# A change to a kernel

A Trainium2 kernel in raw Bass. Each change is traced through the code before it is run; then its result is given, and at the end why.

## The inputs

From the reference program:

~~~python
D_MODEL = 1024
BATCH = 1
SEQ = 512
DEPTH = 1
HEAD_DIM = 64
FOX_HEADS = 8
NSA_HEADS = 8
NSA_KV_HEADS = 2
CMP_BLOCK = 32
CMP_STRIDE = 16
CMP_HIDDEN = 256
SLC_BLOCK = 64
SLC_TOPK = 16
WINDOW = 512
Q_BLOCK = 128
N_GROUPS = 4
EXPERTS_PER_GROUP = 4
N_EXPERTS = N_GROUPS * EXPERTS_PER_GROUP
TOP_K_IN_GROUP = 2
D_EXPERT = 512
RMS_EPS = 1e-6
NEG_INF = -1e30
FORCE_SCORE = 1e4
FOX_W = FOX_HEADS * HEAD_DIM
NSA_W = NSA_HEADS * HEAD_DIM
NSA_KV_W = NSA_KV_HEADS * HEAD_DIM
IN_COLS = (FOX_W, FOX_W, FOX_W, FOX_HEADS,
           NSA_W, NSA_KV_W, NSA_KV_W, NSA_KV_W, NSA_KV_W, NSA_KV_W, NSA_KV_W, 3 * NSA_HEADS,
           D_MODEL, D_MODEL)
D_IN = sum(IN_COLS)
A_HEADS = 8
A_HEAD_DIM = 64
A_WIDTH = A_HEADS * A_HEAD_DIM
DECAY_LORA = 64
ICLR_LORA = 64
DECAY_SCALE = 0.6065306597
GN_EPS = 64e-5
B_HEADS = 8
QK_NOPE_DIM = 64
QK_ROPE_DIM = 32
V_HEAD_DIM = 64
Q_LORA_RANK = 256
KV_LORA_RANK = 128
B_WIDTH = B_HEADS * V_HEAD_DIM
ROPE_THETA = 10000.0
NORM_EPS = 1e-6
def setup_inputs(seed=0):
    out = dict(first_inputs(seed))
    for name, value in second_inputs(seed + 1).items():
        if name != "x":
            out[name + "_2"] = value
    return out
def setup_inputs(seed=0):
    import zlib
    import numpy as np
    out = dict(_drawn_inputs(seed))
    spreads = {}
    factors = {'fox_q_g': 6.794,
     'fox_k_g': 3.632,
     'nsa_q_g': 7.496,
     'nsa_k_g': 5.155,
     'b_router': 8.0,
     'b_gate_2': 23.002,
     'k_k_2': 47.704,
     'gn_bias_2': 57.281,
     'g_q_2': 8.0,
     'g_kv_2': 6.847,
     'w0_2': 3.307,
     'w_decay_up_2': 5.807,
     'w_iclr_up_2': 2.775,
     'k_a_2': 8.0,
     'gn_gain_2': 8.0}
    for name, (base, spread) in spreads.items():
        noise = np.random.default_rng([zlib.crc32(name.encode()), seed]).standard_normal(out[name].shape)
        drawn = base * np.exp(spread * noise) if base else spread * noise
        out[name] = __import__('jax').numpy.asarray(drawn.astype(out[name].dtype))
    for name, factor in factors.items():
        out[name] = (out[name] * factor).astype(out[name].dtype)
    return out
~~~

## The kernel

This version passes the check below. Parts that the changes do not touch are left out, as marked.

~~~python
from contextlib import ExitStack
import numpy as np
import concourse.bass as bass
from concourse import mybir
F32 = mybir.dt.float32
BF16 = mybir.dt.bfloat16
U32 = mybir.dt.uint32
I32 = mybir.dt.int32
ALU = mybir.AluOpType
ACT = mybir.ActivationFunctionType
AX = mybir.AxisListType
EPS = 1e-6
# ... lines 13 to 55 left out
    def wait_ge(self, sem, n):
        if self.seen.get(sem.name, 0) < n:
            self.eng.wait_ge(sem, n)
            self.seen[sem.name] = n
    def after(self):
        if self.n:
            self.eng.wait_ge(self.own, self.n)
    def chain(self, f):
        self.after()
        self.n += 1
        return f().then_inc(self.own, 1)
    def count(self, ins):
        self.n += 1
        ins.then_inc(self.own, 1)
# ... lines 70 to 72 left out
        self.at = {r: 0 for r in rings}
        self.uses = [0] * len(banks)
        self.table = {}
    def take(self, pe, ring, key):
        b = self.rings[ring][self.at[ring] % len(self.rings[ring])]
        self.at[ring] += 1
        assert key not in self.table, key
        self.uses[b] += 1
        self.table[key] = (b, self.uses[b])
        if self.uses[b] > 1:
            pe.wait_ge(self.sfree[b], self.uses[b] - 1)
        return self.banks[b]
    def ap(self, key):
        return self.banks[self.table[key][0]]
    def full(self, key):
        return self.sfull[self.table[key][0]]
    def free(self, key):
        return self.sfree[self.table[key][0]]
    def filled(self, key):
        b, u = self.table[key]
        return self.sfull[b], u
    def drained(self, key):
        b, u = self.table[key]
        return self.sfree[b], u
class Weights:
    def __init__(self, slots, sems):
        self.slots, self.sems, self.count = slots, sems, [0] * len(slots)
        self.table, self.before, self.held, self.ends, self.n = {}, {}, {}, {}, 0
# ... lines 101 to 104 left out
        self.before[name], self.held[s] = self.held.get(s), name
        v = self.slots[s][:, 0:k * cols].rearrange("p (k n) -> p k n", n=cols)
        self.table[name] = (s, v, self.count[s])
    def ap(self, name):
        return self.table[name][1]
    def sem(self, name):
        return self.sems[self.table[name][0]]
# ... lines 112 to 119 left out
        self.sem, self.n = sem, 0
# ... lines 121 to 123 left out
def weave(first, second, take=1, of=1):
    a, b = True, True
    n = 0
    while a or b:
        if a:
            a = next(first, None) is not None
        n += 1
        if b and (n * take % of < take or not a):
            b = next(second, None) is not None
# ... lines 133 to 139 left out
    for _ in steps(items, *stages):
        pass
def after_steps(n, g):
    for _ in range(n):
# ... lines 144 to 146 left out
    def __init__(self, t, n, at=0):
        self.t, self.n, self.at = t, n, at
    def take(self, *shape):
        k = int(np.prod(shape))
        assert self.at + k <= self.n, (self.at, k, self.n)
        v = self.t[:, self.at:self.at + k]
        self.at += k
        if len(shape) == 2:
            v = v.rearrange("p (a b) -> p a b", b=shape[1])
        if len(shape) == 3:
            v = v.rearrange("p (a b c) -> p a b c", b=shape[1], c=shape[2])
        return v
# ... lines 159 to 162 left out
def flat(ap):
    return ap.rearrange("p a b -> p (a b)")
def wcols(w, c0, n, rows=1024):
    return w[0:rows, c0:c0 + n].rearrange("(k p) n -> p k n", p=128)
def build(nc, a, coff, out, xs_dram, ys_dram):
    with ExitStack() as ctx:
        sem = lambda name: ctx.enter_context(nc.semaphore(name))
        pt, vt, st, gt = nc.tensor, nc.vector, nc.scalar, nc.gpsimd
        pe = Eng(nc.tensor, sem("tensor_own"))
        ve = Eng(nc.vector, sem("vector_own"))
        ac = Eng(nc.scalar, sem("scalar_own"))
        po = Eng(nc.gpsimd, sem("gpsimd_own"))
        sy = Eng(nc.sync, sem("sync_own"))
        ncst = sum(v[1] for v in coff.values())
        sb = lambda name, shape, dt=F32: ctx.enter_context(nc.sbuf_tensor(name, shape, dt))
        cst = sb("cst", [128, ncst])
        C = {k: cst[:, o:o + n] for k, (o, n) in coff.items()}
        ident = C["ident"]
# ... lines 181 to 193 left out
        SM = sb("SM", [128, 1024])
        ARN = 29050
        AR = sb("AR", [128, ARN])
        banks = [ctx.enter_context(nc.psum_tensor(f"pb{i}", [128, 512], F32))[:, :] for i in range(8)]
        P = Psum(banks, {"S": (0, 1, 2), "T": (3, 4, 5), "O": (6, 7)},
                 [sem(f"bank{i}_full") for i in range(8)], [sem(f"bank{i}_free") for i in range(8)])
# ... lines 200 to 205 left out
        s_square = sem("squares_ready")
# ... lines 207 to 256 left out
        s_keep = sem("rows_kept")
# ... lines 258 to 265 left out
        s_feat = sem("features_ready")
        s_sig2 = sem("sigmoids2_ready")
        s_ob = sem("gated_heads_ready")
# ... lines 269 to 283 left out
        s_inv = sem("inverse_rows_ready")
# ... lines 285 to 291 stand in the diff
        s_added = sem("expert_rows_added")
        s_mix2 = sem("mixed_rows2_ready")
        s_fin = sem("final_rows_loaded")
# ... lines 295 to 300 left out
        ALLT = range(4)
        mm = pt.matmul
        bar = {"n": 0}
        part = {}
        def barrier(e):
            e.eng.drain().then_inc(s_bar, 1)
            part[e.own.name] = part.get(e.own.name, 0) + 1
            e.wait_ge(s_bar, 4 * part[e.own.name])
# ... lines 309 to 317 left out
        def rstd_ac(m, y):
            ac.wait_ge(*mean_h.nxt())
            ac.chain(lambda: st.activation(y, m, ACT.Ln))
            ac.after()
            st.activation(y, y, ACT.Exp, scale=-0.5).then_inc(s_root, 1)
# ... lines 323 to 420 left out
            vt.tensor_copy(identb[:, :], C["ident"])
            vt.tensor_scalar(nidentb[:, :], C["ident"], -1.0, None, ALU.mult)
            vt.tensor_copy(causb[:, :], C["causal"])
            ve.wait_ge(*P.filled("columns"))
            vt.tensor_copy(PT[:, 8:96], P.ap("columns")[:, 8:96]).then_inc(P.free("columns"), 1)
# ... lines 426 to 640 left out
        def turn4_pe(key, src, n, ring="T"):
            s = P.take(pe, ring, key)
            for j in range(n):
                r = pt.transpose(s[:, j * 128:(j + 1) * 128], src[:, j * 128:(j + 1) * 128], ident)
            r.then_inc(P.full(key), 1)
        def turn4_ac(key, dst, t, n):
            ac.wait_ge(*P.filled(key))
            st.activation(dst[:, 0:n, t * 128:(t + 1) * 128], P.ap(key)[:, 0:n * 128].rearrange(
                "p (k q) -> p k q", q=128), ACT.Copy).then_inc(P.free(key), 1)
# ... lines 650 to 1189 left out
        sums = left_sums + right_sums
# ... lines 1191 to 1279 left out
        small.at = smark
# ... lines 1281 to 1827 left out
        count = {}
# ... lines 1829 to 1855 left out
        base2 = ar.at
# ... lines 1857 to 2063 left out
        small2 = Place(SM, 992)
# ... lines 2065 to 2090 left out
        rT, kaT, vT, cumT, aT, beT, alT = (ar.take(4, 512) for _ in range(7))
# ... lines 2092 to 2103 left out
        dmid, dend, drow = small2.take(4, 16), small2.take(4, 16), small2.take(4, 16)
# ... lines 2105 to 2109 left out
        feat_at = {n: i for i, n in enumerate(feat_order)}
        feat_to = {12: wa}
# ... lines 2112 to 2117 stand in the diff
            po.after()
            gt.memset(res.rearrange("p (c q) -> p c q", q=32)[:, :, 0:1], 0.0).then_inc(s_z, 1)
        def feature_pe(name, c0, n):
            pe.wait_ge(*W.loaded(name))
            s = P.take(pe, "S", ("feat", n))
# ... lines 2123 to 2141 left out
        def features_pe():
# ... lines 2143 to 2176 left out
            def first_gate(t):
# ... lines 2178 to 2183 stand in the diff
            key_scale(0)
# ... lines 2185 to 2194 left out
            key_scale(3)
# ... lines 2196 to 2203 stand in the diff
            for n in range(2):
# ... lines 2205 to 2217 left out
            def exponents(n):
                c_ = scs[n % 2]
# ... lines 2220 to 2242 left out
            first_gate(1)
# ... lines 2244 to 2249 stand in the diff
            st.activation(oA, oA, ACT.Silu).then_inc(s_za, 1)
        def features_ve():
# ... lines 2252 to 2254 left out
            for n in range(4):
                feature_ve(4 + n)
                ve.wait_ge(s_feat, feat_at[4 + n] + 1)
                vt.tensor_scalar(alT[:, n, :], kaT[:, n, :], PT[:, 45 + n:46 + n], None, ALU.mult).then_inc(s_key, 1)
# ... lines 2259 to 2269 left out
            def chain(n):
                kn, be, k_, r_, cm_ = alT[:, n, :], beT[:, n, :], kaT[:, n, :], rT[:, n, :], cumT[:, n, :]
                b, c_ = bufs[n % 2], scs[n % 2]
                c4 = c_.rearrange("p (c q) -> p c q", q=32)
                ve.wait_ge(s_key, n + 1)
                ve.wait_ge(*P.filled(("key_scale", n)))
                vt.tensor_tensor(kn, P.ap(("key_scale", n)), kn, ALU.mult).then_inc(P.free(("key_scale", n)), 1)
                for j in range(2):
                    ve.wait_ge(*P.drained(("lora", n, j)))
                ve.wait_ge(*P.drained(("key_scale", n)))
                ve.chain(lambda: vt.tensor_tensor(be, kn, aT[:, n, :], ALU.mult))
                if n > 1:
                    ve.wait_ge(*P.filled(("dia", n - 2)))
                ve.chain(lambda: vt.tensor_scalar(b, aT[:, n, :], 1.0, PT[:, 49 + n:50 + n], ALU.subtract, ALU.mult))
                ve.chain(lambda: vt.scalar_tensor_tensor(out=k_, in0=b, scalar=1.0, in1=k_, op0=ALU.add, op1=ALU.mult))
                ve.wait_ge(s_feat, feat_at[n] + 1)
                ve.after()
                vt.tensor_tensor(b, r_, k_, ALU.mult).then_inc(s_rk, 1)
                ve.wait_ge(s_z, 5)
                ve.chain(lambda: vt.tensor_tensor_scan(c_, res, cm_, 0.0, ALU.mult, ALU.add))
                ve.chain(lambda: vt.tensor_copy(dmid[:, n, :], c4[:, :, 15]))
                ve.chain(lambda: vt.tensor_tensor(c4, c4, bc(dmid[:, n, :], 32), ALU.subtract))
                ve.after()
                vt.tensor_tensor(aT[:, n, :], c_, cm_, ALU.subtract).then_inc(s_dec, 1)
            def apply(n):
                c_ = scs[n % 2]
# ... lines 2296 to 2299 left out
                vt.scalar_tensor_tensor(out=alT[:, n, :], in0=alT[:, n, :], scalar=-1.0, in1=aT[:, n, :],
                                        op0=ALU.mult, op1=ALU.mult)
# ... lines 2302 to 2308 stand in the diff
            feature_ve(2)
# ... lines 2310 to 2316 left out
            apply(2)
# ... lines 2318 to 2326 stand in the diff
        RBt, AKRK = xp.take(8, 128), xp.take(8, 64)
        beTM, kaTM = xp.take(512), xp.take(512)
        alP = xp.take(4, 128)
        vp = Place(flat(vT), 2048)
        Lc, TTc = vp.take(4, 256), vp.take(4, 256)
        Qt = flat(Lc)[:, 0:512].rearrange("p (n q) -> p n q", q=128)
        cp = Place(flat(cumT), 2048)
        Lp, Tp = cp.take(32, 32), cp.take(32, 32)
        Zt = flat(Lp).rearrange("p (h n) -> p h n", n=128)
        Mt = flat(Tp).rearrange("p (i n k) -> p i n k", n=4, k=64)
# ... lines 2337 to 2343 stand in the diff
        gnb = obp.take(1024)
        bgr = [obp.take(512) for _ in range(2)]
        mx = Place(AR, ARN, tail_at).take(4, 1024)
        oAT = oBT
# ... lines 2348 to 2371 stand in the diff
            for c in range(2):
                gt.dma_start(bgr[c], bgate[:, 1024 + 512 * c:1536 + 512 * c].to_broadcast([128, 512])).then_inc(
                    s_bg[c], 16)
        def chunk_bias_po(c):
            po.wait_ge(*P.drained(("g2", 1, c, 3)))
            gt.dma_start(bgr[c], bgate[:, 512 * c:512 * c + 512].to_broadcast([128, 512])).then_inc(s_bg[c], 16)
        def inverse_sy():
            for hp in range(2):
                sy.wait_ge(*P.drained(("L", hp)))
            nc.sync.dma_start(Ld.rearrange("(t p) f -> p t f", p=128), Lc).then_inc(s_ld, 16)
# ... lines 2382 to 2384 left out
        def inverse_po():
            po.wait_ge(s_inv, 31)
            for h in range(8):
                gt.dma_start(blocks_of(Td, h), Tp[16 * h:16 * h + 16]).then_inc(s_td, 16)
# ... lines 2389 to 2396 stand in the diff
                    tm = tmpT[:, 0:t * t].rearrange("p (j s) -> p j s", s=t)
                    if t > 1:
                        ve.wait_ge(s_inv, t - 1)
                    ve.chain(lambda: vt.tensor_tensor(tm, Tp[:, 0:t, 0:t], mid(Lp[:, t, 0:t], t), ALU.mult))
                    ve.after()
                    vt.reduce_sum(Tp[:, 0:t, t], tm, AX.X).then_inc(s_inv, 1)
                yield 1
# ... lines 2404 to 2421 stand in the diff
                for j, (l, x) in enumerate(((beTM, Zt), (kaTM, vTM))):
                    for n, hp in heads2:
                        for i in group:
                            q, h = slice(32 * i, 32 * i + 32), 2 * n + hp
# ... lines 2426 to 2430 left out
            for t in ALLT:
# ... lines 2432 to 2439 left out
                for n in range(4):
                    for i in range(4):
                        for j, x in enumerate((alT, rT)):
                            for hp in range(2):
                                k0, c0 = 128 * t + 32 * i, 64 * n + 32 * j
# ... lines 2445 to 2456 left out
                pe.wait_ge(s_alp, t + 1)
# ... lines 2458 to 2461 left out
                for hp in range(2):
                    pe.wait_ge(*P.drained(("akrk", t, hp)))
                s = P.take(pe, "T", ("akv", t))
                for h in range(8):
                    for i in range(4):
                        q = slice(32 * i, 32 * i + 32)
                        r = mm(s[q, 64 * h:64 * h + 64], AKRK[q, h, 0:32], vTM[q, t, 64 * h:64 * h + 64],
# ... lines 2469 to 2474 stand in the diff
                for g in range(2):
                    s = P.take(pe, "T", ("z", t, g))
                    for h in range(4 * g, 4 * g + 4):
                        for i in range(4):
                            q = slice(32 * i, 32 * i + 32)
# ... lines 2480 to 2493 left out
                for group in ((0, 1, 2), (3,)):
                    s = {i: P.take(pe, "T", ("m", t, i)) for i in group}
                    for n, hp in heads2:
                        for i in group:
                            q, h = slice(32 * i, 32 * i + 32), 2 * n + hp
                            r = mm(s[i][64 * hp:64 * hp + 64, 64 * n:64 * n + 64], Zt[q, h, 0:64],
                                   beTM[q, 64 * h:64 * h + 64], start=True, stop=True)
                            if (n, hp) == (3, 1):
                                r.then_inc(P.full(("m", t, i)), 1)
                yield 1
                pe.wait_ge(*P.drained(("ka", t)))
                y = P.take(pe, "S", ("y", t))
                for l, x, w_ in ((RBt, Zt, 0), (AKRK, vTM, 1)):
                    for h in range(8):
                        for i in range(4):
                            q = slice(32 * i, 32 * i + 32)
                            lhs = l[q, h, 32:64] if w_ else l[q, h, q]
                            rhs = x[q, t, 64 * h:64 * h + 64] if w_ else x[q, h, 64:128]
                            r = mm(y[q, 64 * h:64 * h + 64], lhs, rhs, start=w_ == 0 and h == 0, stop=True,
                                   skip_group_check=True)
# ... lines 2514 to 2545 stand in the diff
                if t in (1, 2):
# ... lines 2547 to 2549 left out
                gt.tensor_tensor(alP.rearrange("p n (i q) -> p n i q", q=32),
                                 alT[:, :, cs].rearrange("p n (i q) -> p n i q", q=32), bc(d4, 32),
                                 ALU.mult).then_inc(s_alp, 1)
                if t == 0:
                    inverse_po()
                    po.wait_ge(s_tt, 16)
                if t > 0:
                    po.wait_ge(*P.filled(("y", t - 1)))
                    po.wait_ge(*P.filled(("r", 4 * t - 1)))
                gt.tensor_tensor(Qt.rearrange("p n (i q) -> p n i q", q=32),
                                 rT[:, :, cs].rearrange("p n (i q) -> p n i q", q=32), bc(d4, 32),
                                 ALU.mult).then_inc(s_pre, 1)
                for i in range(4):
# ... lines 2563 to 2575 stand in the diff
                    if t > 0:
                        ac.wait_ge(*P.filled(("r", 4 * t - 1)))
                    st.copy(d_, P.ap((nm_, t))).then_inc(P.free((nm_, t)), 1)
# ... lines 2579 to 2583 left out
                st.copy(Bt[:, :, 0:64], v8(P.ap(("al", t)))).then_inc(P.free(("al", t)), 1)
# ... lines 2585 to 2590 stand in the diff
                for g in range(2):
                    ac.wait_ge(*P.filled(("z", t, g)))
                    st.copy(Zt[:, 4 * g:4 * g + 4, :],
                            P.ap(("z", t, g)).rearrange("p (h n) -> p h n", n=128)).then_inc(P.free(("z", t, g)), 1)
                yield 1
                yield 1
# ... lines 2597 to 2602 stand in the diff
                            ac.wait_ge(s_out2, t)
# ... lines 2604 to 2615 stand in the diff
                both_tables()
                rstd_ac(m8, y8)
# ... lines 2618 to 2625 stand in the diff
                    ve.wait_ge(*P.filled(("akrk", t, hp)))
                    if t > 0:
                        ve.wait_ge(*P.filled(("y", t - 1)))
                    vt.tensor_tensor(AKRK.rearrange("p (n two) t -> p n two t", two=2)[:, :, hp, :],
                                     P.ap(("akrk", t, hp))[:, 0:256].rearrange("p (n t) -> p n t", t=64),
                                     mid(C["mask32"], 4), ALU.mult).then_inc(P.free(("akrk", t, hp)), 1)
                for hp in range(2):
                    ve.wait_ge(*P.filled(("rb", t, hp)))
                    vt.tensor_tensor(RBt.rearrange("p (n two) t -> p n two t", two=2)[:, :, hp, :],
                                     P.ap(("rb", t, hp)).rearrange("p (n t) -> p n t", t=128),
# ... lines 2636 to 2641 stand in the diff
                vt.tensor_tensor(Qt, P.ap(("q", t)).rearrange("p (n q) -> p n q", q=128), Qt, ALU.add).then_inc(
                    P.free(("q", t)), 1)
                for i in range(4):
                    ve.wait_ge(s_pre, 5 * t + 2 + i)
                    ve.wait_ge(*P.filled(("m", t, i)))
                    vt.tensor_tensor(Mt[:, i], P.ap(("m", t, i))[:, 0:256].rearrange("p (n k) -> p n k", k=64),
                                     Mt[:, i], ALU.add).then_inc(P.free(("m", t, i)), 1)
                yield 1
                yield 1
                for i in range(4):
                    yield 1
                y = v8(YB)
                ve.wait_ge(*P.drained(("y", t)))
                ve.chain(lambda: vt.reduce_sum(mu8, y, AX.X))
                ve.chain(lambda: vt.tensor_scalar(mu8, mu8, 1.0 / 64, None, ALU.mult))
                ve.after()
                vt.tensor_tensor(y, y, bc(mu8, 64), ALU.subtract).then_inc(s_yc, 1)
# ... lines 2659 to 2670 left out
                vt.tensor_tensor(oA[:, t, :], oA[:, t, :], YB, ALU.mult).then_inc(s_out2, 1)
                ended[t] = True
                yield 1
        def gate_pe(br, c, t):
            pe.wait_ge(*W.loaded(("gate2", c, br)))
            s = P.take(pe, "O", ("g2", br, c, t))
            for k in range(8):
# ... lines 2678 to 2681 left out
                if k % 2:
# ... lines 2683 to 2688 stand in the diff
                if k == 3:
                    r.then_inc(P.full(("u2", br, c, t)), 1)
# ... lines 2691 to 2696 stand in the diff
                    yield from gate_pe(1, c, t)
                    yield from up_pe(1, c, t, oBT, W.ap(("up2", c, 1)), ("up2", c, 1))
            for t in ALLT:
                for c in range(2):
# ... lines 2701 to 2706 stand in the diff
                pe.wait_ge(*P.drained(("oAt", t)))
                for c in range(2):
                    yield from up_pe(0, c, t, oAT, W.ap("up2a")[:, :, 512 * c:512 * c + 512], "up2a")
# ... lines 2710 to 2721 left out
        def dense_ac(ended):
            for c in range(2):
                for t in ALLT:
                    yield from gate_ac(1, c, t)
                    yield 1
                    yield 1
            for t in ALLT:
                for c in range(2):
# ... lines 2730 to 2735 stand in the diff
                    yield 1
                    yield 1
# ... lines 2738 to 2746 left out
        def up_ve(br, c, t):
# ... lines 2748 to 2754 left out
            else:
# ... lines 2756 to 2760 left out
                vt.tensor_tensor(m, m, yb1, ALU.add).then_inc(s_mix2, 1)
            yield 1
        def dense_ve(ended):
            for c in range(2):
                for t in ALLT:
                    yield from gate_ve(1, c, t)
                    yield from up_ve(1, c, t)
            for t in ALLT:
                for c in range(2):
# ... lines 2770 to 2824 stand in the diff
                nc.sync.dma_start(outv[:, t, :], yo[:, t, :]).then_inc(s_out, 16)
            sy.wait_ge(s_out, 64)
        def tensor_first():
# ... lines 2828 to 2832 left out
            barrier(pe)
# ... lines 2834 to 2919 left out
        def tensor_second():
# ... lines 2921 to 2966 stand in the diff
            nc.sync.dma_start(g3, a["g_pre_2"].unsqueeze(0).to_broadcast([128, 1024])).then_inc(s_g3, 16)
# ... lines 2968 to 3029 left out
~~~

## The check

Each version is built for the chip and then run in the instruction-level simulator with its race detector on. The run must end, and the outputs must be finite and agree with the reference within bounds. A version can fail by a data race, a semaphore race, a deadlock, NaN or inf, wrong values, a read of memory that it has not written, or a refusal by the build. The simulator fills memory that was never written with NaN and refuses most reads of bytes that still belong to an earlier tile.

## Change 1, to the kernel above

~~~diff
--- before.py
+++ after.py
@@ -285,7 +285,8 @@
         s_td = sem("inverses_stored")
         s_tt = sem("inverses_loaded")
         s_alp = sem("decayed_keys_ready")
-        s_rz = sem("states_cleared")
+        s_app = sem("decays_applied")
+        s_drow = sem("block_decays_ready")
         s_pre = sem("decayed_receptances_ready")
         s_yc = sem("centred_rows_ready")
         s_out2 = sem("branch_rows_ready")
@@ -2112,6 +2113,7 @@
         for n in range(4):
             feat_to[n], feat_to[4 + n], feat_to[8 + n] = rT[:, n, :], kaT[:, n, :], vT[:, n, :]
         def rwkv_zero_po():
+            po.wait_ge(s_ob, 4)
             gt.memset(raw[0][:, 0:1], 0.0).then_inc(s_z, 1)
             gt.memset(raw[1][:, 0:1], 0.0).then_inc(s_z, 1)
             po.chain(lambda: gt.memset(res, 1.0))
@@ -2178,6 +2180,24 @@
                 pe.wait_ge(*W.loaded("z_a"))
                 proj_pe(("za", t), "S", HT, t, 8, W.ap("z_a"), 0, 512)
                 W.last("z_a", ("za", t))
+            def turn_v(n):
+                pe.wait_ge(s_feat, feat_at[8 + n] + 1)
+                s = P.take(pe, "T", ("vt", n))
+                for t in ALLT:
+                    r = pt.transpose(s[:, t * 128:(t + 1) * 128], vT[:, n, t * 128:(t + 1) * 128], ident)
+                r.then_inc(P.full(("vt", n)), 1)
+            def block_products():
+                pe.wait_ge(s_app, 4)
+                s = [P.take(pe, "T", ("L", hp)) for hp in range(2)]
+                for t in ALLT:
+                    for n in range(4):
+                        for i in range(4):
+                            for hp in range(2):
+                                q, c0, h = slice(128 * t + 32 * i, 128 * t + 32 * i + 32), 128 * t + 32 * n, 64 * hp
+                                r = mm(s[hp][32 * i:32 * i + 32, c0:c0 + 32], alT[h:h + 64, n, q], beT[h:h + 64, n, q],
+                                       start=True, stop=True)
+                                if (t, n, i) == (3, 3, 3):
+                                    r.then_inc(P.full(("L", hp)), 1)
             value(0)
             receptance(1)
             value(1)
@@ -2196,8 +2216,12 @@
             first_gate(1)
             products(3)
             first_gate(2)
+            for n in range(4):
+                turn_v(n)
+            block_products()
             first_gate(3)
         def features_ac():
+            ac.wait_ge(s_ob, 4)
             feature_ac(12)
             ac.wait_ge(s_feat, 1)
             st.activation(wa[0:64, :], wa[0:64, :], ACT.Tanh).then_inc(s_tanh, 1)
@@ -2244,6 +2268,15 @@
             exponents(3)
             st.activation(dmid, dmid, ACT.Exp, scale=-DECAY).then_inc(s_mid, 1)
             first_gate(2)
+            ac.wait_ge(s_app, 4)
+            for n in range(4):
+                ac.wait_ge(*P.filled(("vt", n)))
+                st.copy(vTM[:, :, n * 128:(n + 1) * 128],
+                        P.ap(("vt", n)).rearrange("p (t c) -> p t c", c=128)).then_inc(P.free(("vt", n)), 1)
+            for hp in range(2):
+                ac.wait_ge(*P.filled(("L", hp)))
+                st.copy(Lc.rearrange("p t (n two s) -> p (t n) two s", two=2, s=32)[:, :, hp, :],
+                        P.ap(("L", hp)).rearrange("p (t s) -> p t s", s=32)).then_inc(P.free(("L", hp)), 1)
             first_gate(3)
             for t in ALLT:
                 ac.wait_ge(*P.drained(("za", t)))
@@ -2302,7 +2335,7 @@
                 vt.tensor_copy(dend[:, n, :], cumT[:, n, :].rearrange("p (c q) -> p c q", q=32)[:, :, 31])
                 vt.tensor_tensor(rT[:, n, :], rT[:, n, :], cumT[:, n, :], ALU.mult)
                 vt.tensor_tensor(beT[:, n, :], beT[:, n, :], c_, ALU.mult)
-                ve.count(vt.tensor_tensor(kaT[:, n, :], kaT[:, n, :], c_, ALU.mult))
+                vt.tensor_tensor(kaT[:, n, :], kaT[:, n, :], c_, ALU.mult).then_inc(s_app, 1)
             for n in (8, 1, 9):
                 feature_ve(n)
             chain(0)
@@ -2318,9 +2351,11 @@
             chain(3)
             apply(3)
             ve.wait_ge(s_mid, 1)
-            ve.after()
+            ve.wait_ge(s_app, 4)
             vt.tensor_tensor(drow[:, :, 1:16], dmid[:, :, 1:16], dend[:, :, 0:15], ALU.mult)
-            vt.tensor_copy(drow[:, :, 0:1], dmid[:, :, 0:1])
+            vt.tensor_copy(drow[:, :, 0:1], dmid[:, :, 0:1]).then_inc(s_drow, 1)
+            ve.chain(lambda: vt.memset(Tp, 0.0))
+            ve.chain(lambda: vt.memset(flat(Tp)[:, 0:1024:33], 1.0))
         vTM = aT
         xp = Place(X[:, :, :].rearrange("p a b -> p (a b)"), 4096)
         Bt = xp.take(8, 128)
@@ -2337,7 +2372,8 @@
         mp = Place(AR, mis_at + 2050 + 1024, mis_at - 512)
         YB, YQ = mp.take(512), mp.take(512)
         tmpT = AR[:, mis_at - 512:mis_at + 512]
-        Rs = [mp.take(4, 128) for _ in range(2)]
+        Rs = [mp.take(4, 64) for _ in range(4)]
+        Rs.append(flat(Lc)[:, 512:768].rearrange("p (n v) -> p n v", v=64))
         sgr = [mp.take(512) for _ in range(2)]
         yb1 = mp.take(512)
         obp = Place(flat(oB), 2048)
@@ -2348,24 +2384,12 @@
         bgate = a["b_gate_2"].unsqueeze(0)
         v8 = lambda x: x.rearrange("p (h d) -> p h d", d=64)
         mu8, va8, rs8c, m8, y8 = (small2.take(8) for _ in range(5))
-        rows_of = [(1, 10), (10, 15), (15, 19), (19, 22), (22, 25), (25, 27), (27, 29), (29, 31), (31, 32)]
+        rows_of = [(1, 10), (10, 14), (14, 17), (17, 19), (19, 21), (21, 23)] + [(t, t + 1) for t in range(23, 32)]
+        load_steps, store_steps = 2, 4
         heads2 = [(n, hp) for n in range(4) for hp in range(2)]
         Ld = ys_dram[0:128, :].rearrange("(u p) (x f) -> (u p x) f", p=32, f=256)
         Td = ys_dram[128:256, :].rearrange("(u p) (x f) -> (u p x) f", p=32, f=256)
         blocks_of = lambda d, h: d.rearrange("(c t) (h s) -> h c t s", t=32, s=32)[h]
-        def turn_v_pe():
-            for n in range(4):
-                s = P.take(pe, "T", ("vt", n))
-                for t in ALLT:
-                    r = pt.transpose(s[:, t * 128:(t + 1) * 128], vT[:, n, t * 128:(t + 1) * 128], ident)
-                r.then_inc(P.full(("vt", n)), 1)
-            for n in range(4):
-                pe.wait_ge(*P.drained(("vt", n)))
-        def turn_v_ac():
-            for n in range(4):
-                ac.wait_ge(*P.filled(("vt", n)))
-                st.copy(vTM[:, :, n * 128:(n + 1) * 128],
-                        P.ap(("vt", n)).rearrange("p (t c) -> p t c", c=128)).then_inc(P.free(("vt", n)), 1)
         def chunk_start_po():
             gt.dma_start(gnb[:, 0:512], a["gn_gain_2"].unsqueeze(0).to_broadcast([128, 512])).then_inc(s_gn, 16)
             gt.dma_start(gnb[:, 512:1024], a["gn_bias_2"].unsqueeze(0).to_broadcast([128, 512])).then_inc(s_gn, 16)
@@ -2389,8 +2413,6 @@
             po.wait_ge(s_td, 128)
             gt.dma_start(TTc, Td.rearrange("(t p) f -> p t f", p=128)).then_inc(s_tt, 16)
         def inverse_ve():
-            ve.chain(lambda: vt.memset(Tp, 0.0))
-            ve.chain(lambda: vt.memset(flat(Tp)[:, 0:1024:33], 1.0))
             ve.wait_ge(s_lp, 128)
             for t0, t1 in rows_of:
                 for t in range(t0, t1):
@@ -2404,18 +2426,7 @@
         def chunks_pe(ended):
             def ch(x, n, hp, k0, k1):
                 return x[64 * hp:64 * hp + 64, n, k0:k1]
-            s = [P.take(pe, "T", ("L", hp)) for hp in range(2)]
-            for t in ALLT:
-                for n in range(4):
-                    for i in range(4):
-                        for hp in range(2):
-                            k0, c0 = 128 * t + 32 * i, 128 * t + 32 * n
-                            r = mm(s[hp][32 * i:32 * i + 32, c0:c0 + 32], ch(alT, n, hp, k0, k0 + 32),
-                                   ch(beT, n, hp, k0, k0 + 32), start=True, stop=True)
-                            if (t, n, i) == (3, 3, 3):
-                                r.then_inc(P.full(("L", hp)), 1)
-            yield 1
-            for _ in rows_of:
+            for _ in range(load_steps + len(rows_of)):
                 yield 1
             def own(t, group):
                 s = {i: P.take(pe, "T", ("r", 4 * t + i)) for i in group}
@@ -2469,6 +2480,9 @@
                                start=True, stop=True)
                 r.then_inc(P.full(("akv", t)), 1)
                 yield 1
+                if t == 0:
+                    for _ in range(store_steps):
+                        yield 1
                 pe.wait_ge(s_tt, 16)
                 pe.wait_ge(*P.drained(("al", t)))
                 pe.wait_ge(*P.drained(("akv", t)))
@@ -2514,32 +2528,36 @@
                 own(t, (0, 1, 2))
                 yield 1
                 for i in range(4):
-                    q, b = slice(32 * i, 32 * i + 32), 4 * t + i
+                    b = 4 * t + i
                     if b > 0:
                         pe.wait_ge(*P.drained(("r", b - 1)))
-                        if i == 0:
-                            pe.wait_ge(*P.drained(("q", t)))
                         pe.wait_ge(*P.drained(("m", t, i)))
-                        for n in range(4):
-                            r = mm(y[q, 128 * n:128 * n + 128], Qt[:, n, 32 * i:32 * i + 32], Rs[(b - 1) % 2][:, n, :],
-                                   start=False, stop=True, skip_group_check=True)
-                    if i == 3:
-                        r.then_inc(P.full(("y", t)), 1)
-                    s = P.ap(("r", b))
-                    if b > 0:
+                    if 0 < b < 15:
+                        s = P.ap(("r", b))
                         for n, hp in heads2:
                             k = slice(64 * hp, 64 * hp + 64)
-                            r = mm(s[k, 64 * n:64 * n + 64], Mt[k, i, n, :], Rs[(b - 1) % 2][k, n, k],
+                            r = mm(s[k, 64 * n:64 * n + 64], Mt[k, i, n, :], Rs[(b - 1) % 5][k, n, :],
                                    start=False, stop=True, skip_group_check=True)
                         r.then_inc(P.full(("r", b)), 1)
+                    if i == 3:
+                        pe.wait_ge(*P.drained(("q", t)))
+                        for n, hp in heads2:
+                            k = slice(64 * hp, 64 * hp + 64)
+                            for j in range(4):
+                                if 4 * t + j > 0:
+                                    q = slice(32 * j, 32 * j + 32)
+                                    r = mm(y[q, 128 * n + 64 * hp:128 * n + 64 * hp + 64], Qt[k, n, q],
+                                           Rs[(4 * t + j - 1) % 5][k, n, :], start=False, stop=True, skip_group_check=True)
+                        r.then_inc(P.full(("y", t)), 1)
                     yield 1
-                    if i == 0:
+                    if i == 0 and t < 3:
                         own(t, (3,))
                 ended[t] = True
                 yield 1
         def chunks_po():
-            for x in Rs:
-                gt.memset(x, 0.0).then_inc(s_rz, 1)
+            po.wait_ge(s_keep, 16)
+            po.wait_ge(s_app, 4)
+            po.wait_ge(s_drow, 1)
             for t in ALLT:
                 d4 = drow[:, :, 4 * t:4 * t + 4]
                 cs = slice(t * 128, (t + 1) * 128)
@@ -2563,13 +2581,9 @@
                     gt.tensor_tensor(Mt[:, i], mid(C["eye64"], 4), bc(drow[:, :, 4 * t + i], 64),
                                      ALU.mult).then_inc(s_pre, 1)
         def chunks_ac(ended):
-            for hp in range(2):
-                ac.wait_ge(*P.filled(("L", hp)))
-                st.copy(Lc.rearrange("p t (n two s) -> p (t n) two s", two=2, s=32)[:, :, hp, :],
-                        P.ap(("L", hp)).rearrange("p (t s) -> p t s", s=32)).then_inc(P.free(("L", hp)), 1)
-            yield 1
-            for _ in rows_of:
-                yield 1
+            for _ in range(load_steps + len(rows_of)):
+                yield 1
+            ac.wait_ge(s_keep, 16)
             for t in ALLT:
                 for nm_, d_ in (("be", beTM), ("ka", kaTM)):
                     ac.wait_ge(*P.filled((nm_, t)))
@@ -2585,6 +2599,9 @@
                 ac.wait_ge(*P.filled(("akv", t)))
                 st.copy(Bt[:, :, 64:128], v8(P.ap(("akv", t)))).then_inc(P.free(("akv", t)), 1)
                 yield 1
+                if t == 0:
+                    for _ in range(store_steps):
+                        yield 1
                 ac.wait_ge(s_tt, 16)
                 if t > 0:
                     ac.wait_ge(*P.filled(("r", 4 * t - 1)))
@@ -2597,6 +2614,10 @@
                 yield 1
                 for i in range(4):
                     b = 4 * t + i
+                    if b < 15:
+                        ac.wait_ge(*P.filled(("r", b)))
+                        st.copy(Rs[b % 5], P.ap(("r", b))[:, 0:256].rearrange("p (n v) -> p n v", v=64)).then_inc(
+                            P.free(("r", b)), 1)
                     if i == 3:
                         ac.wait_ge(*P.filled(("y", t)))
                         if t > 0:
@@ -2604,12 +2625,6 @@
                         else:
                             ac.wait_ge(s_inv, 31)
                         st.copy(YB, P.ap(("y", t))).then_inc(P.free(("y", t)), 1)
-                    ac.wait_ge(*P.filled(("r", b)))
-                    ac.wait_ge(s_rz, 2)
-                    for hp in range(2):
-                        k = slice(64 * hp, 64 * hp + 64)
-                        r = st.copy(Rs[b % 2][k, :, k], P.ap(("r", b))[k, 0:256].rearrange("p (n v) -> p n v", v=64))
-                    r.then_inc(P.free(("r", b)), 1)
                     yield 1
                 ac.wait_ge(s_yc, t + 1)
                 st.activation(YQ, YB, ACT.Square).then_inc(s_square, 1)
@@ -2618,8 +2633,10 @@
                 ended[t] = True
                 yield 1
         def chunks_ve(ended):
-            yield 1
+            for _ in range(load_steps):
+                yield 1
             yield from inverse_ve()
+            ve.wait_ge(s_keep, 16)
             for t in ALLT:
                 yield 1
                 for hp in range(2):
@@ -2636,6 +2653,9 @@
                                      mid(C["tri32"], 4), ALU.mult).then_inc(P.free(("rb", t, hp)), 1)
                 yield 1
                 yield 1
+                if t == 0:
+                    for _ in range(store_steps):
+                        yield 1
                 yield 1
                 ve.wait_ge(s_pre, 5 * t + 1)
                 ve.wait_ge(*P.filled(("q", t)))
@@ -2683,6 +2703,7 @@
                     yield 1
         def up_pe(br, c, t, lT, w, name):
             pe.wait_ge(*W.loaded(name))
+            pe.wait_ge(s_ob, 4)
             s = P.take(pe, "O", ("u2", br, c, t))
             for k in range(4):
                 r = mm(s, lT[:, k, t * 128:(t + 1) * 128], w[:, k, :], start=k == 0, stop=k == 3)
@@ -2691,6 +2712,12 @@
                     W.last(name, ("u2", br, c, t))
                 if k % 2:
                     yield 1
+        def mixed_turn_pe(c, t):
+            pe.wait_ge(s_mix2, 2 * t + c + 1)
+            turn4_pe(("mxt", c, t), mx[:, t, c * 512:(c + 1) * 512], 4)
+        def mixed_turn_ac(c, t):
+            ac.wait_ge(s_pre, 16)
+            turn4_ac(("mxt", c, t), mxT[:, 4 * c:4 * c + 4, :], t, 4)
         def dense_pe(ended):
             for c in range(2):
                 for t in ALLT:
@@ -2701,6 +2728,11 @@
                     yield from gate_pe(0, c, t)
                 while t not in ended:
                     yield 1
+                if t == 3:
+                    for u in range(3):
+                        for c in range(2):
+                            mixed_turn_pe(c, u)
+                        yield 1
                 pe.wait_ge(s_out2, t + 1)
                 turn4_pe(("oAt", t), oA[:, t, :], 4, "O")
                 yield 1
@@ -2730,6 +2762,11 @@
                     yield from gate_ac(0, c, t)
                 while t not in ended:
                     yield 1
+                if t == 3:
+                    for u in range(3):
+                        for c in range(2):
+                            mixed_turn_ac(c, u)
+                        yield 1
                 turn4_ac(("oAt", t), oAT, t, 4)
                 yield 1
                 for c in range(2):
@@ -2770,55 +2807,69 @@
                     yield from gate_ve(0, c, t)
                 while t not in ended:
                     yield 1
+                if t == 3:
+                    for u in range(3):
+                        yield 1
                 yield 1
                 for c in range(2):
                     yield from up_ve(0, c, t)
-        gpb = flat(vT)[:, 0:1024]
-        junk = flat(kaT)[:, 0:1024]
-        mxT = AR[:, base2 + 3 * 2048:base2 + 5 * 2048].rearrange("p (a b) -> p a b", b=512)
-        yo = AR[:, base2 + 5 * 2048:base2 + 7 * 2048].rearrange("p (a b) -> p a b", b=1024)
-        fss, frs, fm, fy = (small2.take(4) for _ in range(4))
+        gpb = flat(alT)[:, 0:1024]
+        junk = flat(beT)[:, 0:512]
+        mxT = AR[:, base2:base2 + 2 * 2048].rearrange("p (a b) -> p a b", b=512)
+        yo = AR[:, base2 + 3 * 2048:base2 + 5 * 2048].rearrange("p (a b) -> p a b", b=1024)
+        fss, fst, frs, fm, fy = (small2.take(4) for _ in range(5))
         outv = out[0].rearrange("(t p) d -> p t d", p=128)
         def last_pe():
             for c in range(2):
-                for t in ALLT:
-                    pe.wait_ge(s_mix2, 8)
-                    turn4_pe(("mxt", c, t), mx[:, t, c * 512:(c + 1) * 512], 4)
-            for c in range(2):
-                for t in ALLT:
-                    pe.wait_ge(*P.drained(("mxt", c, t)))
-            for c in range(2):
                 pe.wait_ge(*W.loaded(("w_o", c)))
                 for t in ALLT:
+                    pe.wait_ge(*P.drained(("mxt", 0, t)))
+                    pe.wait_ge(*P.drained(("mxt", 1, t)))
                     proj_pe(("wo2", c, t), "S", mxT, t, 8, W.ap(("w_o", c)), 0, 512)
+                    if (c, t) == (0, 0):
+                        for d in range(2):
+                            mixed_turn_pe(d, 3)
         def last_ac():
             both_tables()
-            for c in range(2):
-                for t in ALLT:
-                    turn4_ac(("mxt", c, t), mxT[:, 4 * c:4 * c + 4, :], t, 4)
-            for c in range(2):
-                for t in ALLT:
-                    ac.wait_ge(*P.filled(("wo2", c, t)))
-                    st.copy(yo[:, t, c * 512:(c + 1) * 512], P.ap(("wo2", c, t))).then_inc(P.free(("wo2", c, t)), 1)
-                    if c == 1:
-                        q = slice(t, t + 1)
-                        ac.wait_ge(*P.drained(("wo2", 0, t)))
-                        ac.wait_ge(*P.drained(("wo2", 1, t)))
-                        st.activation(junk, yo[:, t, :], ACT.Square, accum_out=fss[:, q]).then_inc(s_square, 1)
-                        rstd_ac(fm[:, q], fy[:, q])
+            for t in ALLT:
+                ac.wait_ge(*P.filled(("wo2", 0, t)))
+                ac.wait_ge(s_out2, 4)
+                ac.chain(lambda: st.activation(yo[:, t, 0:512], P.ap(("wo2", 0, t)), ACT.Copy))
+                ac.after()
+                st.activation(junk, P.ap(("wo2", 0, t)), ACT.Square, accum_out=fss[:, t:t + 1]).then_inc(
+                    P.free(("wo2", 0, t)), 1)
+                if t == 0:
+                    for d in range(2):
+                        mixed_turn_ac(d, 3)
+            for t in ALLT:
+                q = slice(t, t + 1)
+                ac.wait_ge(*P.filled(("wo2", 1, t)))
+                st.activation(junk, P.ap(("wo2", 1, t)), ACT.Square, accum_out=fst[:, q]).then_inc(s_square, 1)
+                rstd_ac(fm[:, q], fy[:, q])
         def last_ve():
             for t in ALLT:
                 q = slice(t, t + 1)
+                ve.wait_ge(*P.drained(("wo2", 0, t)))
                 ve.wait_ge(*square_h.nxt())
+                ve.chain(lambda: vt.tensor_tensor(fss[:, q], fss[:, q], fst[:, q], ALU.add))
+                ve.after()
                 rstd_ve(frs[:, q], fss[:, q], 1024, fm[:, q], fy[:, q])
                 ve.wait_ge(s_fin, 32)
-                ve.chain(lambda: vt.scalar_tensor_tensor(out=yo[:, t, :], in0=yo[:, t, :], scalar=frs[:, q], in1=gpb,
-                                                         op0=ALU.mult, op1=ALU.mult))
                 ve.after()
+                ve.count(vt.scalar_tensor_tensor(out=yo[:, t, 0:512], in0=yo[:, t, 0:512], scalar=frs[:, q],
+                                                 in1=gpb[:, 0:512], op0=ALU.mult, op1=ALU.mult))
+                vt.scalar_tensor_tensor(out=yo[:, t, 512:1024], in0=P.ap(("wo2", 1, t)), scalar=frs[:, q],
+                                        in1=gpb[:, 512:1024], op0=ALU.mult, op1=ALU.mult).then_inc(
+                                            P.free(("wo2", 1, t)), 1)
+                ve.after()
+                ve.wait_ge(*P.drained(("wo2", 1, t)))
                 vt.tensor_tensor(yo[:, t, :], yo[:, t, :], X[:, t, :], ALU.add).then_inc(s_yo, 1)
         def last_po():
+            po.wait_ge(*P.filled(("akrk", 3, 1)))
+            po.wait_ge(s_alp, 4)
+            gt.dma_start(gpb, a["g_post_2"].unsqueeze(0).to_broadcast([128, 1024])).then_inc(s_fin, 16)
+            po.wait_ge(*P.filled(("y", 3)))
             gt.dma_start(X[:, :, :], xv).then_inc(s_fin, 16)
-            gt.dma_start(gpb, a["g_post_2"].unsqueeze(0).to_broadcast([128, 1024])).then_inc(s_fin, 16)
         def last_sy():
             for t in ALLT:
                 sy.wait_ge(s_yo, t + 1)
@@ -2921,46 +2972,31 @@
             latent_norm_pe()
             mla_pe()
             mla_att_pe()
-            barrier(pe)
             features_pe()
-            barrier(pe)
-            turn_v_pe()
             ended = {}
-            weave(dense_pe(ended), chunks_pe(ended), 4, 7)
-            barrier(pe)
+            weave(dense_pe(ended), chunks_pe(ended), 5, 7)
             last_pe()
         def scalar_second():
             latent_norm_ac()
             mla_ac()
             mla_att_ac()
-            barrier(ac)
             features_ac()
-            barrier(ac)
-            turn_v_ac()
             ended = {}
-            weave(dense_ac(ended), chunks_ac(ended), 4, 7)
-            barrier(ac)
+            weave(dense_ac(ended), chunks_ac(ended), 5, 7)
             last_ac()
         def vector_second():
             latent_norm_ve()
             mla_ve()
             mla_att_ve()
-            barrier(ve)
             features_ve()
-            barrier(ve)
             ended = {}
-            weave(dense_ve(ended), chunks_ve(ended), 4, 7)
-            barrier(ve)
+            weave(dense_ve(ended), chunks_ve(ended), 5, 7)
             last_ve()
         def gpsimd_second():
             add_rows_po()
-            barrier(po)
             rwkv_zero_po()
-            po.wait_ge(s_keep, 16)
-            barrier(po)
             chunk_start_po()
             chunks_po()
-            barrier(po)
             last_po()
         def sync_second():
             sy.wait_ge(*P.filled("slots_over"))
~~~

### Trace

1. Hunks in order.
 - Semaphores: `s_rz` goes; `s_app` and `s_drow` come.
 - `rwkv_zero_po` and `features_ac` wait `s_ob >= 4`.
 - `features_pe` gains `turn_v` (T ring, reads `vT`) and `block_products` (T ring, two L banks, reads `alT`, `beT`). `features_ac` copies them into `vTM` (= `aT`) and `Lc` (= first half of `vT`).
 - `apply` signals `s_app`. `features_ve` waits it, signals `s_drow` and clears `Tp`.
 - `Rs`: five tiles of [128, 4, 64], the fifth in `Lc` columns 512 to 767. `rows_of` gets 15 entries; load and store steps are added.
 - Chunk loop: block-diagonal `Rs` products over 128 rows become 64-row products per head, all issued at i == 3. r(15) disappears.
 - `up_pe` waits `s_ob`; mixed-row turns move into the dense streams.
 - The tail moves `gpb`, `junk`, `mxT`, `yo`, adds `fst` and reads wo2 from PSUM.
 - The barriers in the second half go.

2. `turn_v` and `block_products`. Can the T ring lock? PE takes vt0 to vt2, and vt3 waits for vt0 to be freed. ScalarE frees it after `ac.wait_ge(s_app, 4)`. VectorE reaches 4 at `apply(3)`, which needs key scale 3 and exponents 3, and both stand earlier on their queues. The L takes then wait for later vt copies, which are next on ScalarE. No cycle.

3. Reuse of those bytes. `vTM` is `aT`, last read by `apply`; the fourth `s_app` increment sits on the last instruction of `apply(3)`, and ScalarE waits for it. `Lc` overwrites `vT`; its copy follows `P.filled(("vt", n))` for all four n, so the transposes have finished reading. `Tp` lies in `cumT`; VectorE waits `s_app >= 4` before clearing it. `Lp` is loaded after both L banks are drained, also past `s_app` 4. Closed.

4. Removed barriers at the chunk start. X becomes `Bt`, `RBt`, `AKRK`, `beTM`, `kaTM`, `alP`. Each writing engine, ScalarE, VectorE and GpSimd, now has `wait_ge(s_keep, 16)` before its first write. `drow` is read by GpSimd after `s_drow >= 1`. `gnb` and `bgr` land in `oB` after `s_ob >= 4`. The lines that increment `s_ob` and those that last read `oB` are left out, so this rests open.

5. Stream lengths. `rows_of` covers (1,10), (10,14), (14,17), (17,19), (19,21), (21,23), then nine single rows 23 to 31: 15 groups and 31 rows, matching `s_inv` 31. PE and ScalarE yield 2 + 15; VectorE yields 2 and then 15. At t == 0 all three yield 4 more. At t == 3 the three dense streams each yield 3 more. The lockstep holds.

6. The `Rs` ring of five. Space: 4 × 256 = 1024 columns, as 2 × 512 before. At t = 1, y(1) reads blocks 3, 4, 5, 6, in slots 3, 4, 0, 1. ScalarE writes block 7 into slot 2 before y(1) is filled; slot 2 held block 2, last read by y(0) and r(3), both finished. Block 8 goes to slot 3 after `ac.wait_ge(*P.filled(("y", 1)))`. At t = 3, y reads blocks 11 to 14 in slots 1, 2, 3, 4. Slot 4 is `Lc[512:768]`, first written at block 4, past `s_tt` and so past the store of `Lc`. `Qt` ends at column 512. No clobber.

7. r(15) is gone. Does anyone wait for it? The waits use `4 * t - 1`, at most 11. ScalarE's copy has `if b < 15`; PE has `0 < b < 15` and `if i == 0 and t < 3: own(t, (3,))`. Closed.

8. The new y products. Lines: `k = slice(64 * hp, 64 * hp + 64)`, `q = slice(32 * j, 32 * j + 32)`, `mm(y[q, 128 * n + 64 * hp:...+64], Qt[k, n, q], Rs[...][k, n, :], start=False, ...)`. The algebra is right: head 2n + hp goes to its own 64 columns, as the block-diagonal form gave. Accumulation flags: y's first phase has set each quadrant's columns, so these add. Values hold.

9. Where do those products sit in the array? Stationary and moving operands start at partition 0 for hp = 0 and at 64 for hp = 1: two different row tiles. The output starts at 32j whichever hp is used, in the single bank of y(t). For t = 1, n = 0, the issue is (hp 0, j 0..3), then (hp 1, j 0..3), with no wait between. Row tile 0 and row tile 64 both write bank y, quadrant 0, at columns 0-63 and 64-127. Does disjointness of columns save it? The Trainium skill's page on PSUM says no: TensorE writes from different row tiles of one tiling mode into one bank and quadrant raise a collision, measured from four fp32 columns up; here there are 64. Its TensorE page says small matmuls on different row groups run concurrently and start about 4 ns apart, so three intervening matmuls need not separate them. The page does state that matmuls start and finish in order, but finish order does not separate overlapping streams, and software must synchronise row tiles.

10. Is the same pattern elsewhere in printed lines? `block_products` has row tiles 64hp but writes `s[hp]`, one bank each. `akrk` and `rb` are keyed by hp, although an `akrk` bank uses only 256 columns. `m` is keyed by i, again 256 columns, with row tile 32i. The r recurrence writes `s[k, ...]` from rows k, so different quadrants. y's first phase writes quadrant i from row tile i. The removed product used all 128 rows of a zero-padded `Rs`, one row tile. Only the new y loop breaks the separation.

11. Tail. `mxT` (presumably over `rT`, `kaT`; the base lines are left out) is written after chunk 3 ended and `s_pre >= 16`. `proj_pe` waits for the mxt turns to be drained; mxt(·, 3) is issued after wo2(0, 0), before wo2(0, 3) needs it. `gpb` in `alT` is loaded after akrk(3, 1) filled and `s_alp` 4; X is reloaded after y(3) filled. Bank wo2(1, t) is read by ScalarE, then by VectorE after `s_square`. `junk` is written repeatedly on ScalarE only, whose queue is strict FIFO. The tail closes except for the unseen placements.

12. Weighing. The counts, rings and buffer reuse that can be traced hold. The certain departure is step 9, first met in y(0), where blocks j = 1..3 already alternate row tiles in one bank. It stands before any tail hazard. The second risk, the `oB` reuse behind `s_ob`, is only possible. The numbers would be right if the checker treats PE writes as serial, which leaves a real chance of passing. The forecast is a PSUM bank conflict between the two row tiles of the y products.

Verdict before the run: it fails with a data race (chance of passing: 45 in 100).

### Result

The version failed with a data race.

~~~text
PsumBankConflict: PSUM bank conflict (core 0): PE WRITE(pb0) and the earlier PE WRITE(pb0) both use PSUM bank 0, partitions 32-63, and nothing orders them: the earlier instruction is PE instruction #4049 and engine PE is only synchronized with PE instructions through #4036. PSUM collision: two Tensor Engine matmuls from different row tiles (stationary operands at SBUF partitions 0 and 64, tiling mode 64x32) write the same PSUM bank quadrant (partitions 32-63 and 32-63) without ordering. The PE array runs different row tiles of one tiling mode concurrently; on trn2 this is NRT error 1004 (PSUM_COLLISION) at 4 or more fp32 columns per matmul and silently wrong sums at 1-2 columns.
Prior Instruction I-8799 :  PE Matmult out=[dt.float32@pb0_set+16384:[[512, 32], [1, 64]]] in=[dt.float32@AR_set+21504:[[29050, 64], [1, 64]], dt.float32@AR_set+8224:[[29050, 64], [1, 32]]] start_tensor_calc=False stop_tensor_calc=True tile_size=(64, 32) tile_position=(0, 32) 
Current Instruction I-8802 :  PE Matmult out=[dt.float32@pb0_set+16448:[[512, 32], [1, 64]]] in=[dt.float32@AR_set+1880704:[[29050, 64], [1, 64]], dt.float32@AR_set+1867424:[[29050, 64], [1, 32]]] start_tensor_calc=False stop_tensor_calc=True tile_size=(64, 32) tile_position=(64, 32) 
~~~

## Trying a fix

Step 9 found this fault: both Matmults write `pb0` at partitions 32-63, that is y(0), n = 0, j = 1. I-8799 is hp 0 from partition 0, I-8802 hp 1 from 64, columns 0-63 and 64-127. A completion wait between the two row tiles is needed.

~~~diff
--- before.py
+++ after.py
@@ -2542,11 +2542,15 @@
                     if i == 3:
                         pe.wait_ge(*P.drained(("q", t)))
-                        for n, hp in heads2:
+                        for hp in range(2):
                             k = slice(64 * hp, 64 * hp + 64)
-                            for j in range(4):
-                                if 4 * t + j > 0:
-                                    q = slice(32 * j, 32 * j + 32)
-                                    r = mm(y[q, 128 * n + 64 * hp:128 * n + 64 * hp + 64], Qt[k, n, q],
-                                           Rs[(4 * t + j - 1) % 5][k, n, :], start=False, stop=True, skip_group_check=True)
+                            for n in range(4):
+                                for j in range(4):
+                                    if 4 * t + j > 0:
+                                        q = slice(32 * j, 32 * j + 32)
+                                        r = mm(y[q, 128 * n + 64 * hp:128 * n + 64 * hp + 64], Qt[k, n, q],
+                                               Rs[(4 * t + j - 1) % 5][k, n, :], start=False, stop=True, skip_group_check=True)
+                            if hp == 0:
+                                pe.count(r)
+                                pe.after()
                         r.then_inc(P.full(("y", t)), 1)
                     yield 1
~~~

All hp 0 products come first; the last one raises TensorE's own semaphore, and `pe.after()` holds every hp 1 product until that count. Only one row tile then writes the y bank at a time. The columns stay disjoint, so the sums stay the same, and `r` still ends on the final product for the full signal. The self-wait follows its increment, so it adds no cycle. The chief risk is a second race in the tail or behind a removed barrier. Chance of passing: 77 in 100.

The patched version failed with a data race.

~~~text
RaceCondition: Single-core race (core 0)
WRITE(AR) without proper synchronization with prior op WRITE(AR) which is Activation instruction #634, but this WRITE is only synchronized with Activation instructions through #633.
Prior Instruction I-10818 : ACT Activation wait:S[scalar_own]>=40 out=[dt.float32@AR_set+14336:[[29050, 128], [1, 512]], dt.float32@SM_set+323:[[1024, 128], [1, 1]]] in=[dt.float32@pb1_set:[[512, 128], [1, 512]], 0, 1, 0] func=ActivationFunctionType.Square  update:S[bank1_free]++1
Current Instruction I-10820 : ACT Activation wait:S[bank2_full]>=90 out=[dt.float32@AR_set+14336:[[29050, 128], [1, 512]], dt.float32@SM_set+324:[[1024, 128], [1, 1]]] in=[dt.float32@pb2_set:[[512, 128], [1, 512]], 0, 1, 0] func=ActivationFunctionType.Square  update:S[squares_ready]++1
Prior Instruction Traceback:
  File 
~~~

### A second try, on top of the first

The y bank conflict is gone, and a second fault in the tail shows. Both instructions are ScalarE `Square` activations in `last_ac` that write `junk`, `AR_set+14336`, 512 columns. I-10818 updates `bank1_free`: it ends the first loop, on wo2(0, 3). I-10820 waits `bank2_full` and updates `squares_ready`: it is wo2(1, 0), opening the second loop. Within the first loop each chained copy and its `ac.after()` cover the preceding square. After wo2(0, 3) no copy follows, so ScalarE is only ordered through #633. The change set this off by squaring both halves into one `junk` without a wait between the loops. A repair needs the completion of the wo2(0, 3) square, which its bank's free count already signals. Later squares are ordered through `rstd_ac`, which waits for the mean made from the preceding square.

~~~diff
--- before.py
+++ after.py
@@ -2848,4 +2848,5 @@
             for t in ALLT:
                 q = slice(t, t + 1)
+                ac.wait_ge(*P.drained(("wo2", 0, 3)))
                 ac.wait_ge(*P.filled(("wo2", 1, t)))
                 st.activation(junk, P.ap(("wo2", 1, t)), ACT.Square, accum_out=fst[:, q]).then_inc(s_square, 1)
~~~

The wait is for the count that I-10818 itself raises, so the second loop's first write of `junk` comes after it. The increment precedes the wait on the same queue and needs nothing from the second loop, so no cycle arises; later passes ask for a count already seen. The run had reached the last squares, so little is left to hide a fault: the two-engine reads of wo2(1, t), the `yo` updates, the stores and the values. Chance of passing: 85 in 100.

The patched version passed the check.

The passing run shows that the two waits suffice, and the second run alone shows the y conflict gone with the first patch; neither version was run on a chip. Both waits are real completion waits and cure the two faults. The change is kept whole. What is given up is the overlap of the hp 0 and hp 1 products in each chunk. The mean that `rstd_ac` waits for is made in left-out lines; its chained `Ln` and `ac.after()`, which are printed, cover the preceding square. Nothing in the printed lines reads `junk`, so no wrong value is shown to follow from the second fault.

## Why change 1 failed

The rule stands in the first message and in the Trainium skill's PSUM page: different row tiles of one tiling mode may not write one bank and quadrant unordered, whatever the columns. Before the change, `Qt[:, n, ...]` with the zero-padded `Rs` used all 128 rows, a single row tile. A chip would be harmed too: the page measured error 1004 from four fp32 columns, and these have 64.

The second run adds the check's rule for `junk`: a ScalarE write to SBUF over an earlier ScalarE write needs a wait or an explicit drain that covers the earlier one's completion. Before the change all tail squares stood in one loop, and each was followed by `rstd_ac`, which waits for a mean.

The trace in hindsight. Step 9 decided the first fault, and step 12 rightly placed its first meeting in y(0). There two matmuls stand between the pair, against the three that step 9 counts for t = 1. Step 10 correctly cleared the other printed tilings.

Step 11 is false in "The tail closes except for the unseen placements", as the second run showed. It took the strict FIFO of ScalarE's queue as enough for `junk`, but queue order is not a completion wait. The check met this only once the y conflict was gone.

Step 7 is incomplete in "The waits use `4 * t - 1`, at most 11": TensorE also waits for `P.drained(("r", b - 1))`, which reaches 14. Its conclusion stands, since nothing waits for r(15).

The remaining counts recompute: 15 groups, 31 rows, slots modulo five. Step 4 rested on left-out `s_ob` lines and step 11 on unseen bases. The patched version leaves both as the change set them and passes, so the check found no fault in either.

To carry over. When a full-height matmul is split into products on different row tiles, check for each PSUM bank and quadrant that no two row tiles of one tiling mode write it between ordering waits; disjoint columns do not help. Give each row tile its own bank or its own quadrants, or put a completion wait between the row tiles. Check scratch tiles in the same way: where one loop hands over to the next, look for the wait that covers the last write.
